# A change to a kernel

A Trainium2 kernel in raw Bass. Each change is traced through the code before it is run; then its result is given, and at the end why.

## The inputs

From the reference program:

~~~python
D_MODEL = 1024
BATCH = 1
SEQ = 1024
DEPTH = 1
DEC_BATCH = 8
DEC_SEQ = 8
PAST_LEN = 8192
PAGE_SIZE = 128
BRANCH_W = D_MODEL // 2
S5_W = BRANCH_W
S5_GROUP = 16
S5_GROUPS = S5_W // S5_GROUP
S5_STATE = 64
S5_DT_MIN = 1e-3
S5_DT_MAX = 1e-1
RWKV_W = BRANCH_W
RWKV_HEAD = 64
RWKV_HEADS = RWKV_W // RWKV_HEAD
DECAY_RANK = 64
ICLR_RANK = 64
GN_EPS = 64e-5
POOL_W = BRANCH_W
POOL_WINDOWS = (2, 4, 8, 16)
POOL_GROUPS = len(POOL_WINDOWS)
POOL_GW = POOL_W // POOL_GROUPS
POOL_BUF = max(POOL_WINDOWS) - 1
N_BRANCH = 3
RWKV_SHIFT_W = 3 * RWKV_W + DECAY_RANK + ICLR_RANK
IN_SIZES = (S5_W, S5_W, RWKV_SHIFT_W, RWKV_W, POOL_W, POOL_W, N_BRANCH * D_MODEL)
IN_W = sum(IN_SIZES)
IN_SPLITS = tuple(int(o) for o in np.cumsum(IN_SIZES)[:-1])
RWKV_SPLITS = tuple(int(o) for o in np.cumsum((RWKV_W, RWKV_W, RWKV_W, DECAY_RANK)))
NORM_EPS = 1e-6
kernel_name = "hybrid_s5_rwkv7_pool_gated_decoder_step"
~~~

The reference program's inputs, by name, type and shape:

~~~text
x_prompt: float32 [1, 1024, 1024]
x_sample: float32 [8, 8, 1024]
state_s5_re: float32 [1, 8, 32, 64]
state_s5_im: float32 [1, 8, 32, 64]
state_rwkv: float32 [1, 8, 8, 64, 64]
state_shift: float32 [1, 8, 1664]
state_pool: float32 [1, 8, 15, 512]
norm_pre: float32 [1, 1024]
norm_post: float32 [1, 1024]
w_in: float32 [1, 1024, 7296]
s5_lam_re: float32 [1, 32, 64]
s5_lam_im: float32 [1, 32, 64]
s5_log_dt: float32 [1, 32]
s5_b_re: float32 [1, 32, 64, 16]
s5_b_im: float32 [1, 32, 64, 16]
s5_c_re: float32 [1, 32, 16, 64]
s5_c_im: float32 [1, 32, 16, 64]
s5_d: float32 [1, 512]
s5_w_glu: float32 [1, 512, 512]
rwkv_mu: float32 [1, 1664]
rwkv_w0: float32 [1, 512]
rwkv_w_w2: float32 [1, 64, 512]
rwkv_a0: float32 [1, 512]
rwkv_w_a2: float32 [1, 64, 512]
rwkv_k_k: float32 [1, 512]
rwkv_k_a: float32 [1, 512]
rwkv_r_k: float32 [1, 8, 64]
rwkv_gn_w: float32 [1, 512]
rwkv_gn_b: float32 [1, 512]
pool_w: float32 [1, 4, 128, 128]
pool_scale: float32 [1, 512]
w_up_s5: float32 [1, 512, 1024]
w_up_rwkv: float32 [1, 512, 1024]
w_up_pool: float32 [1, 512, 1024]
w_o: float32 [1, 1024, 1024]
~~~

## The kernel

This version passes the check below. Parts that the changes do not touch are left out, as marked.

~~~python
from contextlib import ExitStack
import numpy as np
import concourse.bass as bass
from concourse import mybir
ALU = mybir.AluOpType
ACT = mybir.ActivationFunctionType
AX = mybir.AxisListType
F32 = mybir.dt.float32
F32R = mybir.dt.float32r
P = 128
D = 1024
KT = D // P
SEQ = 1024
NB, NS = 8, 8
NT = SEQ + NB * NS
W = 512
WB = W // P
H, HD = 8, 64
C = 64
RB = 13
G, GC = 32, 16
L5 = 8
J5 = NT // L5
JP = SEQ // L5
# ... lines 25 to 46 left out
class Chain:
    def __init__(self, eng, sem, base=0):
        self.eng, self.sem, self.base, self.n = eng, sem, base, 0
    def after(self, ins):
        ins.then_inc(self.sem, 1)
        self.n += 1
    def wait(self, back=0):
        self.eng.wait_ge(self.sem, self.base + (self.n - back))
# ... lines 55 to 57 left out
def phase_start(nc, io, e):
    with nc.semaphore("ident_made") as made, nc.semaphore("eps_made") as eps, nc.Block() as block:
# ... lines 60 to 67 left out
        def _(pool):
            pool.memset(e.ident, 0.0).then_inc(made, 1)
            pool.wait_ge(made, 1)
            pool.affine_select(out=e.ident, in_=e.ident, compare_op=ALU.not_equal, fill=1.0, base=0, pattern=[[-1, P]],
                               channel_multiplier=1).then_inc(made, 1)
# ... lines 73 to 78 left out
class Setup:
    def __init__(self, nc, io, e, ctx):
        sem = lambda n: nc.alloc_semaphore(name=n)
        self.io, self.e = io, e
        self.rows = ctx.enter_context(nc.sbuf_tensor("vec_rows", [NVEC, P], F32))
# ... lines 84 to 86 left out
        self.loaded, self.masks, self.flipped, self.made = sem("setup_loaded"), sem("setup_masks"), sem("setup_flipped"), sem("setup_made")
# ... lines 88 to 92 left out
        for name, (at, k) in VAT.items():
# ... lines 94 to 97 left out
    def gpsimd(self, pool, lo):
        e, masks = self.e, self.masks
        ch = Chain(pool, masks)
        def select(out, base, pattern, mult, fill=0.0, op=ALU.is_ge):
            ch.wait()
            ch.after(pool.affine_select(out=out, in_=out, compare_op=op, fill=fill, base=base,
                                        pattern=pattern, channel_multiplier=mult))
# ... lines 105 to 112 left out
        for h0 in (0, C):
            select(e.eye2[h0:h0 + C, :], 0, [[-1, C]], 1, 1.0, ALU.not_equal)
# ... lines 115 to 123 left out
        for h0 in (0, C):
            select(e.up_strict[h0:h0 + C, :], -1, [[1, C]], -1)
            select(e.up_incl[h0:h0 + C, :], 0, [[1, C]], -1)
            select(e.pair_st[h0:h0 + C, :].rearrange("p (q h) -> p q h", h=2)[:, :, 1], 0, [[-2, C // 2]], 1, -1.0, ALU.not_equal)
# ... lines 128 to 149 left out
    def vector(self, dve):
        e, ps, ps2, flipped, made = self.e, self.ps, self.ps2, self.flipped, self.made
        ch = Chain(dve, made)
# ... lines 153 to 156 left out
        at = VAT["k_a"][0]
        ch.after(dve.tensor_scalar(e.one_minus_ka[:, :], e.vec[:, at:at + 4], -1.0, 1.0, ALU.mult, ALU.add))
        ch.wait()
def phase_norm(nc, io, e):
    with ExitStack() as ctx:
        sem = lambda n: nc.alloc_semaphore(name=n)
        sb = lambda n, s, d=F32: ctx.enter_context(nc.sbuf_tensor(n, s, d))
# ... lines 164 to 168 left out
        sq_done, root_done, rs_done, xn_done, flipped, hi_done, lo_done = [sem(n) for n in (
# ... lines 170 to 293 left out
        at = 0
# ... lines 295 to 309 left out
class MakeParams:
    LOADS = 17
    def __init__(self, nc, io, ctx, room_a, room_b, room_c):
        sem = lambda n: ctx.enter_context(nc.semaphore(n))
        sb = lambda n, s, d=F32: ctx.enter_context(nc.sbuf_tensor(n, s, d))
# ... lines 315 to 317 left out
        at = 2 * G * GC
# ... lines 319 to 327 left out
        self.loaded, self.flipped, self.taken, self.angle, self.sines, self.chain, self.made = [sem("par_" + n) for n in (
            "loaded", "flipped", "taken", "angle", "sines", "chain", "made")]
    def sync(self, sp):
# ... lines 331 to 333 left out
        for half in range(2):
            hs = slice(HD * half, HD * half + HD)
# ... lines 336 to 365 left out
    def vector(self, dve):
        ch = Chain(dve, self.chain)
        tt, ts = dve.tensor_tensor, dve.tensor_scalar
# ... lines 369 to 414 left out
            ch.wait()
            ch.after(tt(wv[:, 0, q + 1, :], u1, u2, ALU.subtract))
            op(ts(wv[:, 1, q + 1, :], u3, 2.0, None, ALU.mult))
            if q >= 2:
                a, b = wv[:, 0, q + 1, :], wv[:, 1, q + 1, :]
                ch.after(tt(u1, a, a, ALU.mult))
                op(tt(u2, b, b, ALU.mult))
                op(tt(u3, u1, u2, ALU.add))
                op(ts(u3, u3, -0.5, 1.5, ALU.mult, ALU.add))
                ch.after(tt(a, a, u3, ALU.mult))
                op(tt(b, b, u3, ALU.mult))
        op(tt(m2, mag, mag, ALU.mult))
        op(tt(m2, m2, m2, ALU.mult))
        op(tt(v.mag8, m2, m2, ALU.mult))
        ch.after(dve.memset(pw[:, 0, 0, :], 1.0))
        ch.after(dve.memset(pw[:, 1, 0, :], 0.0))
        ch.after(dve.tensor_copy(pw[:, 0, 1, :], ar))
        op(dve.tensor_copy(pw[:, 1, 1, :], ai))
        t3 = lambda k, m: tmp[:, k * 256:k * 256 + m * G].rearrange("p (s g) -> p s g", s=m)
        m = 1
        while m < L:
            w = [pw[:, z, m:m + 1, :].to_broadcast((P, m, G)) for z in range(2)]
            x, y = pw[:, 0, 1:m + 1, :], pw[:, 1, 1:m + 1, :]
            for z, (a, b, o) in enumerate(((0, 1, ALU.subtract), (1, 0, ALU.add))):
                ch.after(tt(t3(0, m), x, w[a], ALU.mult))
                op(tt(t3(1, m), y, w[b], ALU.mult))
                op(tt(pw[:, z, m + 1:2 * m + 1, :], t3(0, m), t3(1, m), o))
            m *= 2
        ch.after(tt(u1, lr, lr, ALU.mult))
        op(tt(u2, li, li, ALU.mult))
        op(tt(den, u1, u2, ALU.add))
        ch.after(dve.reciprocal(den, den))
        op(ts(ar, ar, -1.0, None, ALU.add))
        for dst, (x, y, o) in ((cor, (lr, li, ALU.add)), (coi, (li, lr, ALU.subtract))):
            a_, b_ = (ar, ai)
            ch.after(tt(u1, a_ if o == ALU.add else b_, lr, ALU.mult))
            op(tt(u2, b_ if o == ALU.add else a_, li, ALU.mult))
            op(tt(u3, u1, u2, o))
            op(tt(dst, u3, den, ALU.mult))
        op(ts(braw[0:HD, 1], braw[0:HD, 1], -1.0, None, ALU.mult))
        gb = lambda x: x.rearrange("p (g o) -> p g o", o=1).to_broadcast((P, G, GC))
        ta, tb = (tmp[:, k * 512:(k + 1) * 512].rearrange("p (g c) -> p g c", g=G) for k in range(2))
        for z, o in enumerate((ALU.add, ALU.subtract)):
            ch.after(tt(ta, braw[:, z], gb(cor), ALU.mult))
            op(tt(tb, braw[:, 1 - z], gb(coi), ALU.mult))
            op(tt(bt[:, z], ta, tb, o))
        dve.sem_inc(self.made, 1)
FIRST_S5 = 14
PER_BATCH = 12
GB = G // WB
SUBS = [(0, 3), (3, 6), (6, 8)]
def later(b):
    return 1 if b < WB - 1 else 0
def phase_project(nc, io, e):
    blocks, R = FIRST_BLOCKS, RW
    n_it, L = len(blocks) // R, L5
    units = len(UNITS)
    with ExitStack() as ctx:
        sem = lambda n: nc.alloc_semaphore(name=n)
        sb = lambda n, s, d=F32: ctx.enter_context(nc.sbuf_tensor(n, s, d))
        wst, whi, wlo, w_loaded, hi_done, lo_done = e.wst, e.whi, e.wlo, e.w_loaded, e.w_hi, e.w_lo
        out, ps = e.proj_out, e.proj_ps
        Q = [ctx.enter_context(nc.psum_tensor(f"s5_ps{i}", [P, 512], F32)) for i in range(5)]
        stored = [sem(f"p_stored{i}") for i in range(R)]
        mm_done, ev_done, zero = e.p_mm, e.p_ev, sem("p_zero")
        es_flat, rot_flat, gsc_flat = e.s5_rooms
        es = es_flat[:, :].rearrange("p (z g n) -> p z g n", z=2, g=GB)
        rot = rot_flat[:, :].rearrange("p (z g j) -> p z g j", z=2, g=GB)
        gsc = gsc_flat[:, :].rearrange("p (g j) -> p g j", g=GB)
        par = e.par
        par.ps, par.c_ps = Q[0:2], Q[2:4]
        v = par.v
        dtab, toep = sb("s5_dtab", [P, GB, L + 1, GC]), sb("s5_toep", [P, GB, P])
        ebuf_flat = sb("s5_ebuf", [P, GB * L * GC])
        ebuf = ebuf_flat[:, :].rearrange("p (g s c) -> p g s c", g=GB, s=L)
        kt = ebuf_flat[0:GC, :].rearrange("p (g n) -> p g n", g=GB)
        rtmp = sb("rot_tmp", [P, 2, GB, JP // 2])
        u5, hprev, ycut = sb("s5_u", [P, GB, J5]), sb("s5_hprev", [P, GB, J5]), sb("s5_ycut", [P, GB, J5])
        xs, fin = sb("s5_x_sample", [P, G, NB]), sb("s5_fin", [P, G])
        ta_flat, t_b = sb("s5_ta", [P, 3 * 3 * JP]), sb("s5_tb", [P, 2, 3, JP])
# ... lines 495 to 507 stand in the diff
            return slice(GB * b, GB * b + GB)
        def sub(b, k):
            a, z = SUBS[k]
            return slice(a, z), z - a, 3 * b + k
        with nc.Block() as block:
            @block.sync
            def _(sp):
                def store(n):
                    sp.wait_ge(ev_done, LAST_UNIT[n] + 1)
                    if n < WB:
                        sp.dma_start(e.u5_scr[:, n], out[:, n % R, 1:1 + NT].rearrange("p (s j) -> p s j", s=L)).then_inc(stored[n % R], 16)
                    else:
                        sp.dma_start(e.scratch[blocks[n]], out[:, n % R, :]).then_inc(stored[n % R], 16)
                def store_last():
                    n, cut = len(blocks) - 1, 1 + CH[2][0]
                    for a, z, units_done in ((0, cut, units - 1), (cut, NT + 1, units)):
                        sp.wait_ge(ev_done, units_done)
                        sp.dma_start(e.scratch[blocks[n], :, a:z], out[:, n % R, a:z]).then_inc(stored[n % R], 16)
                def load_u5(b):
                    sp.wait_ge(stored[b % R], 16 * (b // R + 1))
                    if b:
                        sp.wait_ge(y_mm, 3 * b)
                    for s in range(L):
                        sp.dma_start(u5[GC * s:GC * s + GC, :, :], e.u5_scr.rearrange("(q c) b s j -> s c b q j", c=GC)[s][:, b]).then_inc(u5_loaded, 16)
                def load_toep(b):
                    sp.wait_ge(skip_in, 2 * (b + 1))
                    sp.wait_ge(toep_zeroed, 1)
                    for s in range(L):
                        sp.dma_start(toep[GC * s:GC * s + GC, :, GC * s:P], kt[:, :, 0:P - GC * s]).then_inc(toep_loaded, 16)
                def store_y(b):
                    sp.wait_ge(y_sb, 3 * (b + 1))
                    for t in range(L):
                        sp.dma_start(e.y5_scr.rearrange("(q c) b t j -> t c b q j", c=GC)[t][:, b], ycut[GC * t:GC * t + GC, :, :]).then_inc(y_st, 16)
                sp.dma_start(skip[:, :], io["s5_d"][0].rearrange("(g c) -> c g", c=GC), allow_slow_non_contiguous=True).then_inc(skip_loaded, 16)
                for n in range(len(blocks) + R):
                    if R <= n < len(blocks) + AHEAD:
                        sp.wait_ge(lo_done, n - R + 1)
                        load_w(sp, io, e, n)
                    if R <= n < len(blocks) + R - 1:
                        store(n - R)
                    if n >= 6 and n % 4 == 2 and (n - 6) // 4 < WB:
                        load_u5((n - 6) // 4)
                    if n >= 8 and n % 4 == 0 and (n - 8) // 4 < WB:
                        load_toep((n - 8) // 4)
                    if n >= 10 and n % 4 == 2 and (n - 10) // 4 < WB:
                        store_y((n - 10) // 4)
                store_last()
                for r in range(R):
                    sp.wait_ge(stored[r], 16 * n_it if r < R - 1 else 16 * (n_it + 1))
                sp.wait_ge(y_st, 16 * WB * L)
                sp.wait_ge(out_st, 64)
            @block.gpsimd
            def _(pool):
                ch = Chain(pool, ptab)
# ... lines 562 to 573 stand in the diff
                        pool.wait_ge(par.made, 1)
                        if b:
                            pool.wait_ge(hdone, 3 * b)
                        ch.after(pool.memset(rot[:, 0, :, 0:1], 1.0))
                        ch.after(pool.memset(rot[:, 1, :, 0:1], 0.0))
                    for q in range(first, last):
                        m = 1 << q
                        for z, (a, c, op) in enumerate(((0, 1, ALU.subtract), (1, 0, ALU.add))):
                            ta, tb = rtmp[:, 0, :, 0:m], rtmp[:, 1, :, 0:m]
                            ch.wait()
                            ch.after(pool.tensor_tensor(ta, rot[:, 0, :, 0:m], gb(v.wv[:, a, 3 + q, gr], m), ALU.mult))
                            ch.after(pool.tensor_tensor(tb, rot[:, 1, :, 0:m], gb(v.wv[:, c, 3 + q, gr], m), ALU.mult))
                            ch.wait()
                            ch.after(pool.tensor_tensor(rot[:, z, :, m:2 * m], ta, tb, op))
                    if last == 7:
                        ch.wait()
                        pool.sem_inc(rot_made, 1)
                def rotate_back(b):
                    for k in range(len(SUBS)):
                        gr, n, at = sub(b, k)
                        pool.wait_ge(scan, GB * b + gr.stop)
                        if at >= 2:
                            pool.wait_ge(hdone, at - 1)
                        pool.tensor_tensor(t_a[:, 1 + at % 2, 0:n, :], gsc[:, gr, :], rot[:, 0, gr, :], ALU.mult).then_inc(back, 1)
                for n in range(R, len(blocks) + 2):
                    if n < len(blocks) + AHEAD:
                        pool.wait_ge(hi_done, n + 1)
                        pool.tensor_tensor(wlo[n % R], wst[n % R], whi[n % R].bitcast(F32), ALU.subtract).then_inc(lo_done, 1)
                    b, at = divmod(n - 6, WB)
                    if n >= 6 and b < WB:
                        if at == 0:
                            rotations(b, 0, 5)
                        if at == 1:
# ... lines 607 to 619 stand in the diff
                    tq = tq_all[:, :].rearrange("p (s g c) -> p s g c", s=3, g=GB)
                    for s0 in range(0, count, 3):
                        some = range(s0, min(s0 + 3, count))
                        for s in some:
                            pb = [gb(v.pw[:, z, power(s), gr], GC) for z in range(2)]
                            ch.after(tt(dst[:, :, s, :], x[:, 0, gr], pb[0], ALU.mult))
                            ch.after(tt(tq[:, s - s0], x[:, 1, gr], pb[1], ALU.mult))
                        ch.wait()
                        for s in some:
                            ch.after(tt(dst[:, :, s, :], dst[:, :, s, :], tq[:, s - s0], o))
                        ch.wait()
                def tables(b):
                    gr = groups(b)
                    if b:
                        dve.wait_ge(toep_loaded, 16 * L * b)
                    table(ebuf, v.bt, gr, lambda s: L - 1 - s, L, ALU.add)
                    dve.sem_inc(etab, 1)
                    if b:
                        dve.wait_ge(y_mm, 3 * b)
                    table(dtab, v.cst, gr, lambda s: s, L + 1, ALU.subtract)
                    dve.sem_inc(dtab_made, 1)
                    if b == 0:
                        dve.wait_ge(skip_loaded, 16)
                    tt(skip_diag[:, :, :], e.ident[0:GC, 0:GC].rearrange("p (o c) -> p o c", o=1).to_broadcast((GC, GB, GC)),
                       skip[:, gr].rearrange("p (g o) -> p g o", o=1).to_broadcast((GC, GB, GC)), ALU.mult).then_inc(skip_in, 1)
                    dve.memset(hprev[:, :, 0:1], 0.0).then_inc(hz, 1)
                    dve.tensor_copy(hprev[:, :, JP:J5].rearrange("p g b -> p b g"), v.h0[:, 0, :, gr]).then_inc(hz, 1)
                    dve.wait_ge(k_sb, 2 * (b + 1))
                    dve.wait_ge(skip_in, 2 * b + 1)
                    tt(kt[:, :, 0:GC], kt[:, :, 0:GC], skip_diag[:, :, :], ALU.add).then_inc(skip_in, 1)
# ... lines 650 to 659 stand in the diff
                    ch.after(tt(hprev[:, gr, 1:JP], ta[:, 0:n, 0:JP - 1], t_b[:, 1, 0:n, 0:JP - 1], ALU.add))
                    ch.wait()
                    dve.sem_inc(hdone, 1)
                def forward(b, k):
                    gr, n, at = sub(b, k)
                    dve.wait_ge(x_mm, at + 1)
                    x, ix = (Q[z][:, 0:n * J5].rearrange("p (g j) -> p g j", g=n) for z in range(2))
                    ch.after(tt(t_a[:, 0, 0:n, :], x[:, :, 0:JP], rot[:, 0, gr, :], ALU.mult))
                    ch.after(tt(t_b[:, 0, 0:n, :], ix[:, :, 0:JP], rot[:, 1, gr, :], ALU.mult))
                    ch.after(dve.tensor_copy(xs[:, GB * b + gr.start:GB * b + gr.stop, :], x[:, :, JP:J5]))
                    ch.wait()
                    dve.sem_inc(x_used, 1)
                    ch.after(tt(t_a[:, 0, 0:n, :], t_a[:, 0, 0:n, :], t_b[:, 0, 0:n, :], ALU.subtract))
                    ch.wait()
                    for q, g in enumerate(range(gr.start, gr.stop)):
                        dve.tensor_tensor_scan(gsc[:, g, :], v.mag8[:, GB * b + g:GB * b + g + 1].to_broadcast((P, JP)), t_a[:, 0, q, :], 0.0,
                                               ALU.mult, ALU.add).then_inc(scan, 1)
                    dve.wait_ge(scan, GB * b + gr.stop)
                for b in range(WB):
                    tables(b)
                    for k in range(len(SUBS)):
                        forward(b, k)
                        if k:
                            rotate_back(b, k - 1)
                    rotate_back(b, len(SUBS) - 1)
                ab = [v.pw[:, z, L:L + 1, :].to_broadcast((P, NB, G)) for z in range(2)]
                ch.after(tt(fa, v.h0[:, 0], ab[0], ALU.mult))
                ch.after(tt(fb, v.h0[:, 1], ab[1], ALU.mult))
                ch.wait()
                ch.after(tt(fa, fa, fb, ALU.add))
                ch.wait()
                ch.after(tt(snew, fa, xs[:, :, :].rearrange("p g b -> p b g"), ALU.add))
                ch.wait()
                dve.sem_inc(fins, 2)
            @block.tensor
            def _(pe):
                def project(u):
                    n, c = UNITS[u]
                    at, w = CH[c]
                    if c == 0:
                        pe.wait_ge(lo_done, n + 1)
                    pe.wait_ge(ev_done, u - 2)
                    for k in range(KT):
                        mm = split_mm(pe, ps[u % R][:, 0:w], whi[n % R][:, k], wlo[n % R][:, k], e.h_hi[:, k, at:at + w],
                                      e.h_lo[:, k, at:at + w], k == 0, k == KT - 1)
                    mm.then_inc(mm_done, 1)
                def flip(b, h):
                    if h:
                        pe.wait_ge(es_sb, 2 * b + 1)
                    elif b:
                        pe.wait_ge(k_sb, 2 * b)
                    pe.wait_ge(etab, b + 1)
                    for g in range(4):
                        mm = pe.transpose(Q[4][:, g * P:(g + 1) * P], ebuf[:, 4 * h + g, :, :].rearrange("p s c -> p (s c)"), e.ident)
                    mm.then_inc(eflip, 1)
                def kernels(b, h):
                    if h:
                        pe.wait_ge(k_sb, 2 * b + 1)
                    else:
                        pe.wait_ge(es_sb, 2 * b + 2)
                    pe.wait_ge(dtab_made, b + 1)
                    for g in range(4):
                        mm = pe.matmul(Q[4][0:GC, g * P:(g + 1) * P], v.bt[:, 0, GB * b + 4 * h + g, :],
                                       dtab[:, 4 * h + g, 0:L, :].rearrange("p t c -> p (t c)"), start=True, stop=True)
                    mm.then_inc(kmm, 1)
                def inputs(b, k):
                    gr, n, at = sub(b, k)
                    if k == 0:
                        pe.wait_ge(u5_loaded, 16 * L * (b + 1))
                        pe.wait_ge(es2_sb, 4 * (b + 1))
                        if b == 0:
                            pe.wait_ge(par.taken, 4)
                    if at:
                        pe.wait_ge(x_used, at)
                    for z in range(2):
# ... lines 735 to 748 stand in the diff
                        pe.wait_ge(toep_loaded, 16 * L * (b + 1))
                        pe.wait_ge(hz, 2 * (b + 1))
                    if at:
                        pe.wait_ge(y_sb, at)
                    pe.wait_ge(hdone, at + 1)
                    for q, g in enumerate(range(gr.start, gr.stop)):
                        o = Q[3][:, q * J5:(q + 1) * J5]
                        pe.matmul(o, toep[:, g, :], u5[:, g, :], start=True, stop=False)
                        mm = pe.matmul(o, dtab[:, g, 1:L + 1, :].rearrange("p t c -> p (t c)"), hprev[:, g, :], start=False, stop=True)
                    mm.then_inc(y_mm, 1)
                def s5(b, at):
                    if at in (3, 4):
                        flip(b, at - 3)
                    if at in (5, 6):
# ... lines 763 to 770 stand in the diff
                        outputs(b - 1, 2)
                def final_states():
                    pe.wait_ge(fins, 2)
                    pe.transpose(Q[0][0:G, 0:P], fin[:, :], e.ident).then_inc(finflip, 1)
                    for q in range(2):
                        mm = pe.transpose(Q[1][:, q * P:(q + 1) * P], snew[:, 4 * q:4 * q + 4, :].rearrange("p b g -> p (b g)"), e.ident)
                    mm.then_inc(finflip, 1)
                for u in range(R, units):
                    if u == units - 1:
                        final_states()
                    project(u)
                    if u == R:
                        par.tensor(pe, e)
                    if u >= FIRST_S5:
                        s5(*divmod(u - FIRST_S5, PER_BATCH))
            @block.scalar
            def _(act):
                def split(n):
                    act.wait_ge(w_loaded[n % R], 16 * (n // R + 1))
                    act.activation(whi[n % R], wst[n % R], ACT.Copy).then_inc(hi_done, 1)
                def take(u):
                    n, c = UNITS[u]
                    at, w = CH[c]
                    if c == 0:
                        act.wait_ge(stored[n % R], 16 * (n // R))
                    act.wait_ge(mm_done, u + 1)
                    if n < WB:
                        act.activation(chunked(out[:, n % R, 1:1 + NT], at, w), by_time(ps[u % R][:, 0:w]), ACT.Copy).then_inc(ev_done, 1)
                    else:
                        act.activation(out[:, n % R, 1 + at:1 + at + w], ps[u % R][:, 0:w], ACT.Copy).then_inc(ev_done, 1)
                def take_es(b, h):
                    r = slice(4 * h, 4 * h + 4)
                    act.wait_ge(eflip, 2 * b + h + 1)
                    if h == 0 and b:
                        act.wait_ge(x_mm, 3 * b)
                    act.activation(es[:, 0, r, :], Q[4][:, :].rearrange("p (g n) -> p g n", g=4), ACT.Copy).then_inc(es_sb, 1)
                    act.wait_ge(es_sb, 2 * b + h + 1)
                    act.activation(es[:, 1, r, 0:HD], es[:, 0, r, HD:P], ACT.Copy, scale=-1.0).then_inc(es2_sb, 1)
                    act.activation(es[:, 1, r, HD:P], es[:, 0, r, 0:HD], ACT.Copy).then_inc(es2_sb, 1)
# ... lines 810 to 815 stand in the diff
                        act.wait_ge(y_st, 16 * L * b)
                    act.wait_ge(y_mm, at + 1)
                    act.activation(ycut[:, gr, :], Q[3][:, 0:n * J5].rearrange("p (g j) -> p g j", g=n), ACT.Copy).then_inc(y_sb, 1)
                def s5(b, at):
                    if at in (3, 4):
# ... lines 821 to 826 stand in the diff
                        take_y(b - 1, 2)
                act.wait_ge(zero, R)
                for u in range(R, units):
                    if u == units - 1:
                        act.wait_ge(finflip, 2)
                        act.activation(fin_rows[:, :], Q[0][0:G, 0:P], ACT.Copy).then_inc(fin_sb, 1)
                        act.activation(s_rows[:, :, :], Q[1][:, 0:2 * P].rearrange("p (q n) -> p q n", q=2), ACT.Copy).then_inc(fin_sb, 1)
                        act.wait_ge(fin_sb, 2)
                        for z, name in enumerate(("re", "im")):
                            zs = slice(HD * z, HD * z + HD)
                            act.dma_start(e.outs["p_s5_" + name][0, 0], fin_rows[:, zs]).then_inc(out_st, 16)
                            act.dma_start(e.outs["s_s5_" + name][0].rearrange("b g n -> (b g) n").rearrange("(q p) n -> p q n", p=P), s_rows[:, :, zs]).then_inc(out_st, 16)
                    take(u)
                    if u == 6:
                        par.scalar(act)
                    if u >= FIRST_S5:
                        s5(*divmod(u - FIRST_S5, PER_BATCH))
                    if u in LAST_UNIT and LAST_UNIT.index(u) + R < len(blocks) + AHEAD:
                        split(LAST_UNIT.index(u) + R)
FILL_BLOCKS = ([B_S5Z + b for b in range(4)] + [B_RWZ + b for b in range(4)] + [B_PLZ + b for b in range(4)]
               + [B_GATE + b for b in range(24)])
PIECES = 4
BEFORE = {"turn": 5, "A": 8, "T": 10, "X0": 12, "XT0": 14, "X1": 16, "XT1": 18, "X2": 20, "XT2": 22, "X3": 24, "XT3": 26,
          "X4": 28, "XT4": 28, "Z0": 30, "W0": 30, "S0": 32, "Z1": 33, "W1": 33, "S1": 35, "O": 36, "lora": 37, "ssq": 40,
          "ON": 42, "end": 48}
BEFORE_SAMPLE = {"turn": 8, "A": 16, "T": 24}
HEAD = {"lora": 12, "ssq": 20, "end": 24}
N_FILL = len(FILL_BLOCKS)
N_PIECES = N_FILL * 3 * PIECES
N_UNITS = N_FILL * 3
GLU0 = N_UNITS
UP0 = N_UNITS + 3 * WB
def pieces(i, stage_name):
    at = HEAD["end"] + i * BEFORE["end"]
    if i < TILES:
        return at + BEFORE[stage_name]
    return min(N_PIECES, at + BEFORE_SAMPLE.get(stage_name, N_PIECES))
UP_WEIGHTS = ("w_up_s5", "w_up_rwkv", "w_up_pool")
UPS = [(br, m, c) for br in range(3) for m in range(KT) for c in range(3)]
N_UP = len(UPS)
PAIR = 6
POOL_AT = (8, 10, 13, 14)
XY = 4
OUT_AT = 2 * KT
PROD = [((1, 2), 0), ((3, 5), 0), ((3, 5), 1), ((4, 0), 0)]
XB, TXB, XTB = (1, 2), (3, 5), (4, 0)
class Tile:
    def __init__(self, e, i, prompt):
        self.i, self.prompt = i, prompt
        self.T = P if prompt else NB * NS
        self.halves = (0, 1) if prompt else (0,)
        self.turned = slice(0, P) if prompt else slice(C, P)
        self.levels = 5 if prompt else 2
        self.strict = e.up_strict if prompt else e.s_strict
        self.incl = e.up_incl if prompt else e.s_incl
        self.keep = e.keep_p if prompt else e.keep_s
        self.step = C if prompt else NS
    def fv(self, t):
        return t[:, 0:4 * self.T].rearrange("p (b t) -> p b t", b=4)
def phase_rwkv(nc, io, e):
    with ExitStack() as ctx:
        sem = lambda n: nc.alloc_semaphore(name=n)
        sb = lambda n, s, d=F32: ctx.enter_context(nc.sbuf_tensor(n, s, d))
        wst, whi, wlo, stage = e.fw, e.fw_hi, e.fw_lo, sb("f_out", [P, 3, CH[0][1]])
        fps = [ctx.enter_context(nc.psum_tensor(f"f_ps{i}", [P, 512], F32)) for i in range(2)]
        fw_loaded = [sem(f"fw_loaded{i}") for i in range(2)]
        f_stored = [sem(f"f_stored{i}") for i in range(3)]
        fw_hi, fw_lo, f_mm, f_free = sem("fw_hi"), sem("fw_lo"), sem("f_mm"), sem("f_bank_free")
        tiles = ExitStack()
        sb = lambda n, s, d=F32: tiles.enter_context(nc.sbuf_tensor(n, s, d))
        raw, feats = sb("raw", [P, RB, P + 1]), sb("beta_kappa_rho", [P, 3, 4 * P])
        pm_all = sb("pm", [P, 2 * RB * P + 3 * P])
        pms = [pm_all[:, n * RB * P:(n + 1) * RB * P].rearrange("p (r t) -> p r t", t=P) for n in range(2)]
        fm = lambda n: sb(n, [P, 4 * P])[:, :]
        tw = sb("tw", [64, P])
        sg, av, cs, pr, pi, kk0, sq, nr, kk, kf, bonus, y_tile = (fm(n) for n in (
            "sg", "a_bC", "cs", "decay_prod", "decay_inv", "kk0_b", "sq_alpha", "norm_kC", "kk", "kf_gsq", "rk_bonus", "y_tile"))
        bb, bC, kC, alpha, bt = kk0, av, nr, sq, bonus
        beta, kappa, rho = (feats[:, n] for n in range(3))
        heads3 = lambda n: sb(n, [P, H, HD])[:, :, :]
# ... lines 907 to 914 left out
        gsq, on = kf.rearrange("p (h k) -> p h k", h=H), xm
# ... lines 916 to 924 left out
        sb = lambda n, s, d=F32: ctx.enter_context(nc.sbuf_tensor(n, s, d))
# ... lines 926 to 955 left out
        (y5_loaded, w5_loaded, z5_loaded, gelu, u_made, out5, hi5, lo5, r_prod, r_hi, r_lo, gated, summed, m_hi, m_lo,
         t_loaded, flip_old, flip, tails, taken, stored, p_ready, p_chain, p_mm, p_out, p_hi, p_lo) = [sem("e_" + n) for n in (
             "y5_loaded", "w5_loaded", "z5_loaded", "gelu", "u_made", "out5", "hi5", "lo5", "r_prod", "r_hi", "r_lo", "gated", "summed",
             "m_hi", "m_lo", "t_loaded", "flip_old", "flip", "tails", "taken", "stored", "p_ready", "p_chain", "p_mm", "p_out", "p_hi", "p_lo")]
        (wo_split, wo_made, gp_loaded, o_mm, o_sq, o_s1_done, o_root_done, o_rs, o_normed, o_summed) = [sem("o_" + n) for n in (
            "w_hi", "w_lo", "g_loaded", "mm", "sq", "s1_done", "root_done", "rs", "normed", "summed")]
        wo_loaded = [sem(f"o_w_loaded{i}") for i in range(2)]
        xr_loaded, yo_stored = [sem(f"o_x_loaded{i}") for i in range(XY)], [sem(f"o_y_stored{i}") for i in range(XY)]
        out_tiles = [(t * P, P if t < TILES else NB * NS) for t in range(TILES + 1)]
        yz_loaded = [sem(f"e_yz_loaded{i}") for i in range(2)]
        g_loaded = [sem(f"e_g_loaded{i}") for i in range(3)]
        ux_loaded = [sem(f"e_ux_loaded{i}") for i in range(2)]
# ... lines 968 to 970 left out
        Q = [ctx.enter_context(nc.psum_tensor(f"q{i}", [P, 512], F32)) for i in range(6)]
        ev = {n: sem("r_" + n) for n in (
            "raw_loaded", "pm", "shift", "tanh", "lora_mm", "gates", "sq", "ssq_mm", "floor", "root", "cs", "decay", "kf", "feat",
            "bonus", "turned", "turned_sb", "prod_mm", "t_init", "tm_mm", "tm_sb", "prod_sb", "abm", "abm0", "x_mm", "x_sb",
            "tx_mm", "tmn", "xt_mm", "ttn", "y_mm", "y_sb", "z0_mm", "w_sb", "tw_mm", "nz_sb", "s1_mm", "s_sb", "o0_mm",
# ... lines 976 to 997 left out
        with nc.Block() as block:
# ... lines 999 to 1142 left out
            def _(act):
# ... lines 1144 to 1185 left out
                def body(t):
# ... lines 1187 to 1206 left out
                    evacuate("turn")
                    for q, bank in enumerate((4, 5, 0)):
                        act.wait_ge(ev["turned"], i * 3 + (q + 1))
                        if t.prompt:
                            d, rows = (vt, bCt, kCt)[q], slice(0, P)
                        else:
                            d, rows = (vz, kCs, kCs)[q], (slice(0, T), slice(T, P), slice(0, T))[q]
# ... lines 1214 to 1218 left out
                    for n in range(t.levels):
                        evacuate(f"X{n}")
                        for q in range(2):
                            act.wait_ge(ev["x_mm"], level_at(t, n, q))
                            act.activation(xm[t.turned, 4 * q:4 * q + 4], q4(XB[q])[t.turned], ACT.Copy).then_inc(ev["x_sb"], 1)
                    act.wait_ge(ev["y_mm"], i + 1)
                    act.activation(yk[t.turned], Q[3][t.turned, :].rearrange("p (h k) -> p h k", h=H), ACT.Copy).then_inc(ev["y_sb"], 1)
# ... lines 1226 to 1229 left out
                    for c in t.halves:
                        evacuate(f"W{c}")
                        rows = slice(C * c, C * c + C) if t.prompt else slice(T, P)
                        tw_ = Q[3][:, :].rearrange("p (h k) -> p h k", h=H)
                        if t.prompt:
                            act.wait_ge(ev["tw_mm"], i * 2 + (c + 1))
                            other = slice(C * (1 - c), C * (1 - c) + C)
# ... lines 1237 to 1412 left out
            def _(dve):
                ch_sem = sem("r_vec_chain")
                ch = Chain(dve, ch_sem)
                tt = dve.tensor_tensor
                def shift(t, part):
# ... lines 1418 to 1428 left out
                    elif part < 3:
                        rs = (slice(0, 7), slice(7, RB))[part - 1]
# ... lines 1431 to 1480 left out
                def body(t):
# ... lines 1482 to 1495 left out
                    rows, rs = slice(0, T), t.turned
# ... lines 1497 to 1504 left out
                    for n, (dst, m) in enumerate(((ak, t.strict), (rk, t.incl), (rb, t.incl)), 1):
                        to = rows
                        if n == 3 and not t.prompt:
                            dst, to = rk, slice(T, P)
                        dve.wait_ge(ev["prod_mm"], i * 4 + (3, 3, 4)[n - 1])
                        ch.after(tt(half(dst[to], 0), prod(n, 0, to), mb(m, to), ALU.mult))
                        tt(half(dst[to], 1), prod(n, 1, to), mb(m, to), ALU.mult).then_inc(ev["prod_sb"], 1)
# ... lines 1512 to 1515 left out
                    for n in range(t.levels):
                        for q in range(2):
                            hs = slice(4 * q, 4 * q + 4)
# ... lines 1519 to 1523 left out
                    for c in t.halves:
                        dve.wait_ge(ev["y_sb"], i + 1)
                        if t.prompt:
                            rc = slice(C * (1 - c), C * (1 - c) + C)
# ... lines 1528 to 1637 left out
                pch = Chain(dve, p_chain)
# ... lines 1639 to 1701 left out
                def out_rows(t):
# ... lines 1703 to 1710 left out
                    for h in range(2):
                        d = slice(512 * h, 512 * h + 512)
# ... lines 1713 to 1783 left out
            def _(pe):
                mm_ = pe.matmul
                one = dict(start=True, stop=True)
                def sample_state():
# ... lines 1788 to 1793 left out
                    for r, bank in enumerate((0, 3, 4, 5)):
                        for q in range(8):
                            for par in (0, 1):
                                h0 = slice(HD * par, HD * par + HD)
# ... lines 1798 to 1865 left out
                def out_mm(t, h, k):
                    at, n = out_tiles[t]
                    d = slice(512 * h, 512 * h + 512)
# ... lines 1869 to 1933 left out
                def body(t):
                    i, fv, T = t.i, t.fv, t.T
                    def fill(stage_name):
# ... lines 1937 to 1940 left out
                    fill("turn")
                    if not t.prompt:
                        pe.wait_ge(ev["s0_sb"], 4)
                    for q, (bank, src) in enumerate(((4, None), (5, bC), (0, kC))):
                        if q == 1:
                            fill("A")
# ... lines 1947 to 1955 left out
                    for n, (l, r_) in enumerate(((beta, alpha), (kappa, alpha), (kappa, rho), (beta, rho))):
# ... lines 1957 to 1959 left out
                        def product(to, z):
                            for b in range(4):
                                for c in t.halves:
                                    for par in (0, 1):
                                        h0 = slice(HD * par, HD * par + HD)
                                        mm = mm_(Q[banks[par]][C * to[c]:C * to[c] + C, (4 * z + b) * C:(4 * z + b + 1) * C], fv(l)[h0, b, C * c:C * c + C],
# ... lines 1966 to 1970 left out
                    fill("T")
                    pe.wait_ge(ev["t_init"], i + 1)
                    for q in range(2):
                        for h in range(4 * q, 4 * q + 4):
                            for c in t.halves:
                                hc, ho = (slice(C * k, C * k + C) for k in (1 - c, c))
                                mm = mm_(Q[XB[q]][ho, (h % 4) * C:(h % 4 + 1) * C], tt_[hc, h, :], e.ident[hc, hc], **one)
                        mm.then_inc(ev["tm_mm"], 1)
                    for n in range(t.levels):
                        fill(f"X{n}")
# ... lines 1981 to 1985 left out
                        for q in range(2):
# ... lines 1987 to 1993 left out
                            mm.then_inc(ev["x_mm"], 1)
                        if n == 0:
                            pe.wait_ge(ev["prod_sb"], i * 3 + 3)
                        if last:
# ... lines 1998 to 2002 left out
                            mm.then_inc(ev["y_mm"], 1)
                        fill(f"XT{n}")
# ... lines 2005 to 2017 left out
                    def by_state(c, co, l, s, banks):
                        for b in range(4):
                            for par in (0, 1):
                                h0 = slice(HD * par, HD * par + HD)
                                mm = mm_(Q[banks[par]][C * co:C * co + C, b * HD:(b + 1) * HD], fv(l)[h0, b, C * c:C * c + C], s[h0, b, :], **one)
                        return mm
                    def to_state(c, l, r, fresh):
                        for b in range(4):
                            for par in (0, 1):
                                h, rows = 2 * b + par, slice(C * c, C * c + C)
# ... lines 2028 to 2030 left out
                    if t.prompt:
                        for c in t.halves:
                            fill(f"Z{c}")
                            s = (s_a, s_b)[c]
                            if c == 0:
# ... lines 2036 to 2040 left out
                                pe.wait_ge(ev["y_sb"], i + 1)
# ... lines 2042 to 2048 left out
                            fill(f"W{c}")
# ... lines 2050 to 2053 left out
                            fill(f"S{c}")
                            pe.wait_ge(ev["nz_sb"], i * 2 + (c + 1))
                            to_state(c, bCt, nz, False).then_inc(ev["s1_mm"], 1)
                        fill("O")
# ... lines 2058 to 2066 left out
                        fill("lora")
                        lora(after)
                        fill("ssq")
                        norms(after)
                    else:
                        fill("Z0")
# ... lines 2073 to 2075 left out
                        for b in range(4):
                            for x in range(NB):
                                for par in (0, 1):
                                    h0 = slice(HD * par, HD * par + HD)
# ... lines 2080 to 2084 left out
                        for z, bank in enumerate((2, 4)):
                            for b in range(4):
                                of = zo[:, z, b * NB:(b + 1) * NB, :].rearrange("p q s -> p (q s)")
                                if z == 0:
                                    mm_(Q[bank][T:P, b * P:(b + 1) * P], of, e.ident, **one)
                                else:
                                    mm = pe.transpose(Q[bank][0:T, b * P:(b + 1) * P], of, e.ident)
# ... lines 2092 to 2094 left out
                        pe.wait_ge(ev["y_sb"], i + 1)
# ... lines 2096 to 2135 left out
                    fill("ON")
# ... lines 2137 to 2140 left out
                    if t.prompt:
                        fill("end")
# ... lines 2143 to 2168 left out
def build(nc, io, outs):
# ... lines 2170 to 2176 left out
    with ExitStack() as ctx:
        sb = lambda n, s, d=F32: ctx.enter_context(nc.sbuf_tensor(n, s, d))
# ... lines 2179 to 2182 left out
        with ExitStack() as rctx:
# ... lines 2184 to 2208 left out
            with ExitStack() as pctx:
# ... lines 2210 to 2214 left out
                e.s5_rooms = [sbp(n, [P, k]) for n, k in (("s5_es", 2 * GB * P), ("s5_rot", 2 * GB * JP), ("s5_scan", GB * JP))]
# ... lines 2216 to 2301 left out
~~~

## The check

Each version is built for the chip and then run in the instruction-level simulator with its race detector on. The run must end, and the outputs must be finite and agree with the reference within bounds. A version can fail by a data race, a semaphore race, a deadlock, NaN or inf, wrong values, a read of memory that it has not written, or a refusal by the build. The simulator fills memory that was never written with NaN and refuses most reads of bytes that still belong to an earlier tile. The race detector takes semaphore waits and drains, with what follows from them, as order. Queue order serves between TensorE's matmuls and transposes, except in the row-tile case below; on another engine it does not order a compute instruction's write after an earlier compute instruction's read, whatever the distance. It also counts as data races, when nothing orders them, two engines on one PSUM bank and 32-partition quadrant, reads included; two matmuls from different row tiles of one tiling mode into one bank and quadrant; and two Pool instructions in which different Q7 cores both read or both write the same 16 partitions, the cores being counted from each operand's start partition. A wait on an engine's compute instruction covers its earlier compute instructions. Most reads of SBUF or PSUM bytes last written under another tensor's name are refused, padding included.

## Change 1, to the kernel above

~~~diff
--- before.py
+++ after.py
@@ -495,13 +495,13 @@
         t_a = ta_flat[:, :].rearrange("p (n g j) -> p n g j", n=3, g=3)
         snew, fa, fb = (ta_flat[:, n * NB * G:(n + 1) * NB * G].rearrange("p (b g) -> p b g", g=G) for n in range(3))
         tq_all = sb("t5_tmp", [P, 3 * GB * GC])
-        perm = sb("s5_perm", [P, P])
+        half_turn, sign = sb("s5_half_turn", [P, 2, 3 * JP]), sb("s5_sign", [P, 1])
         skip, skip_diag = sb("s5_skip", [GC, G]), sb("s5_skip_diag", [GC, GB, GC])
         fin_rows, s_rows = sb("s5_fin_rows", [G, P]), sb("s5_s_rows", [P, 2, P])
-        (etab, dtab_made, eflip, es_sb, es2_sb, kmm, k_sb, skip_loaded, skip_in, toep_zeroed, toep_loaded, u5_loaded, rot_made, permd,
-         x_mm, x_used, scan, back, i_mm, hz, hdone, y_mm, y_sb, y_st, fins, finflip, fin_sb, out_st, chain, ptab) = [sem("s5_" + n) for n in (
+        (etab, dtab_made, eflip, es_sb, es2_sb, kmm, k_sb, skip_loaded, skip_in, toep_zeroed, toep_loaded, u5_loaded, rot_made, sign_made,
+         x_mm, x_used, scan, back, swapped, hz, hdone, y_mm, y_sb, y_st, fins, finflip, fin_sb, out_st, chain, ptab) = [sem("s5_" + n) for n in (
              "etab", "dtab_made", "eflip", "es_sb", "es2_sb", "kmm", "k_sb", "skip_loaded", "skip_in", "toep_zeroed", "toep_loaded",
-             "u5_loaded", "rot_made", "permd", "x_mm", "x_used", "scan", "back", "i_mm", "hz", "hdone", "y_mm", "y_sb", "y_st", "fins",
+             "u5_loaded", "rot_made", "sign_made", "x_mm", "x_used", "scan", "back", "swapped", "hz", "hdone", "y_mm", "y_sb", "y_st", "fins",
              "finflip", "fin_sb", "out_st", "chain", "ptab")]
         gb = lambda x, m: x.rearrange("p (g o) -> p g o", o=1).to_broadcast((P, GB, m))
         def groups(b):
@@ -562,12 +562,6 @@
                 for r in range(R):
                     pool.memset(out[:, r, 0:1], 0.0).then_inc(zero, 1)
                 pool.memset(toep[:, :, :], 0.0).then_inc(toep_zeroed, 1)
-                pc = Chain(pool, permd)
-                pc.after(pool.memset(perm[:, :], 0.0))
-                for base, fill in ((HD, 1.0), (-HD, -1.0)):
-                    pc.wait()
-                    pc.after(pool.affine_select(out=perm[:, :], in_=perm[:, :], compare_op=ALU.not_equal, fill=fill, base=base,
-                                                pattern=[[-1, P]], channel_multiplier=1))
                 def rotations(b, first, last):
                     gr = groups(b)
                     if first == 0:
@@ -607,13 +601,14 @@
                             rotations(b, 5, 7)
                         if at == 3:
                             rotate_back(b)
-                pool.wait_ge(permd, 3)
                 pool.wait_ge(lo_done, len(blocks) + AHEAD)
             @block.vector
             def _(dve):
                 ch = Chain(dve, chain)
                 tt = dve.tensor_tensor
                 dve.memset(e.s_a[:, :, :], 0.0)
+                dve.memset(sign[0:HD], -1.0).then_inc(sign_made, 1)
+                dve.memset(sign[HD:P], 1.0).then_inc(sign_made, 1)
                 par.vector_take(dve)
                 par.vector(dve)
                 def table(dst, x, gr, power, count, o):
@@ -650,10 +645,12 @@
                     dve.wait_ge(rot_made, b + 1)
                 def rotate_back(b, k):
                     gr, n, at = sub(b, k)
-                    dve.wait_ge(i_mm, at + 1)
-                    ig = Q[2][:, 0:n * JP].rearrange("p (g j) -> p g j", g=n)
+                    dve.wait_ge(swapped, 32 * (at + 1))
+                    if at == 0:
+                        dve.wait_ge(sign_made, 2)
+                    ig = half_turn[:, at % 2, 0:n * JP].rearrange("p (g j) -> p g j", g=n)
                     ta = t_a[:, 1 + at % 2]
-                    ch.after(tt(t_b[:, 1, 0:n, :], ig, rot[:, 1, gr, :], ALU.mult))
+                    ch.after(dve.scalar_tensor_tensor(out=t_b[:, 1, 0:n, :], in0=ig, scalar=sign[:, 0:1], in1=rot[:, 1, gr, :], op0=ALU.mult, op1=ALU.mult))
                     ch.wait()
                     dve.wait_ge(back, at + 1)
                     ch.after(tt(fin[:, GB * b + gr.start:GB * b + gr.stop], ta[:, 0:n, JP - 1], t_b[:, 1, 0:n, JP - 1], ALU.add))
@@ -735,14 +732,6 @@
                         for q, g in enumerate(range(gr.start, gr.stop)):
                             mm = pe.matmul(Q[z][:, q * J5:(q + 1) * J5], es[:, z, g, :], u5[:, g, :], start=True, stop=True)
                     mm.then_inc(x_mm, 1)
-                def turn(b, k):
-                    gr, n, at = sub(b, k)
-                    if at == 0:
-                        pe.wait_ge(permd, 3)
-                    pe.wait_ge(scan, GB * b + gr.stop)
-                    if at:
-                        pe.wait_ge(hdone, at)
-                    pe.matmul(Q[2][:, 0:n * JP], perm[:, :], gsc[:, gr, :].rearrange("p g j -> p (g j)"), start=True, stop=True).then_inc(i_mm, 1)
                 def outputs(b, k):
                     gr, n, at = sub(b, k)
                     if k == 0:
@@ -763,8 +752,6 @@
                         kernels(b, at - 5)
                     if at in (7, 8, 9):
                         inputs(b, at - 7)
-                    if 0 <= at - 8 - later(b) < 3:
-                        turn(b, at - 8 - later(b))
                     if 0 <= at - 9 - later(b) < 3:
                         outputs(b, at - 9 - later(b))
                     if at == 0 and b and later(b - 1):
@@ -810,6 +797,13 @@
                 def take_kernels(b, h):
                     act.wait_ge(kmm, 2 * b + h + 1)
                     act.activation(kt[:, 4 * h:4 * h + 4, :], Q[4][0:GC, :].rearrange("p (g n) -> p g n", g=4), ACT.Copy).then_inc(k_sb, 1)
+                def swap(b, k):
+                    gr, n, at = sub(b, k)
+                    act.wait_ge(scan, GB * b + gr.stop)
+                    if at >= 2:
+                        act.wait_ge(hdone, at - 1)
+                    for to, of in ((slice(0, HD), slice(HD, P)), (slice(HD, P), slice(0, HD))):
+                        act.dma_start(half_turn[to, at % 2, 0:n * JP].rearrange("p (g j) -> p g j", g=n), gsc[of, gr, :]).then_inc(swapped, 16)
                 def take_y(b, k):
                     gr, n, at = sub(b, k)
                     if k == 0 and b:
@@ -821,6 +815,8 @@
                         take_es(b, at - 3)
                     if at in (5, 6):
                         take_kernels(b, at - 5)
+                    if at in (8, 9, 10):
+                        swap(b, at - 8)
                     if 0 <= at - 9 - later(b) < 3:
                         take_y(b, at - 9 - later(b))
                     if at == 0 and b and later(b - 1):
~~~

### Trace

1. The diff, hunk by hunk.
   - Declarations: `perm` [P,P] goes. `half_turn` [P, 2, 3*JP] and `sign` [P,1] come. Semaphores `permd` and `i_mm` become `sign_made` and `swapped`.
   - Pool: the memset and two `affine_select` that built `perm` go, and so does the final `pool.wait_ge(permd, 3)`.
   - DVE start: two memsets write `sign[0:HD]` = -1 and `sign[HD:P]` = 1, each raising `sign_made`.
   - DVE `rotate_back`: it waits on `swapped` at `32 * (at + 1)` and reads `half_turn[:, at % 2]` instead of Q[2], through `scalar_tensor_tensor`.
   - PE: `turn` and its call go.
   - ACT: `swap(b, k)` issues two DMAs from `gsc` to `half_turn`, each +16 on `swapped`. It is called at at = 8, 9, 10.

2. Values. The old matrix had +1 where 64 + p - m = 0, so output m >= 64 took gsc[m-64]. It had -1 where p = m + 64, so output m < 64 took -gsc[m+64]. The new DMAs put rows 64..127 in rows 0..63 and rows 0..63 in rows 64..127, with sign -1 below and +1 above. The product with `rot[:, 1]` is the same quantity.

3. Shapes and legality. JP = 128. SUBS gives n = 3, 3, 2, so 384, 384 and 256 floats per partition. `half_turn` has 384 per slot. Both sides of each DMA are [64, n, 128] with partitions in dim 0 and a contiguous last dim, and the dtype is F32 on both, so no cast. DMA from SBUF to SBUF on the ACT queue is plain HWDGE. In the DVE instruction, in0, in1, the scalar and the output are all in SBUF from partition 0, so their quadrants are equal. SBUF grows by 3072 + 4 - 512 = 2564 bytes per partition before padding. The total cannot be formed from the printed lines.

4. `sign`: is it written before it is read? Two DVE memsets raise `sign_made` to 2, and `if at == 0: dve.wait_ge(sign_made, 2)` precedes the first read. The Trainium skill's Vector page says that the DRAIN after each op does not make a same-engine read after write safe; the check takes a semaphore wait as order, and this is one. Closed.

5. Does `swap` read finished scans? `scan` rises once per group. swap(0,0) waits 3, swap(0,1) waits 6, swap(0,2) waits 8, swap(3,2) waits 32. All increments are from DVE instructions in order. The source rows are complete.

6. Is a `half_turn` slot still being read when it is refilled? at = 2 reuses slot 0 and waits `hdone >= 1`, raised after rotate_back(0) ends with `ch.wait()` and `dve.sem_inc(hdone, 1)`. at = 7 waits hdone 6, that is rotate_back(5), the same slot 1. at = 11 waits 10, rotate_back(9). Closed, provided `hdone` implies that the old DMAs had landed, which rests on the `swapped` wait.

7. Progress. At at = 8, ACT waits for scan 3, which needs x_mm 1 from PE inputs(0,0) at at = 7, plus rot_made from Pool. DVE's order is forward 0, forward 1, rotate_back 0, forward 2, rotate_back 1, rotate_back 2. forward 1 needs x_mm 2 from PE's at = 8, and PE does not wait on the swaps there. swap(0,2) at at = 10 waits hdone 1, which needs swap 0 (already issued) and `back` 1 from Pool. For b = 3, `later` is 0: take_y(3,0) runs at at = 9, behind y_mm, which needs hdone 10 and hence the swap issued at at = 8. R and UNITS are left out, so the exact Pool stage cannot be counted. The printed order shows no cycle.

8. `gsc` overwrite by the next block: forward(1,0) writes gsc groups 0..2 while DMAs of swap(0,0) might read them. DVE reaches it only after rotate_back(0,2), whose wait is `swapped >= 96`. By then three swaps, 6 DMAs x 16 = 96, have been issued and swap(1,0) cannot have been, since it needs scan 11. At 96 all of block 0 has landed. Closed.

9. What can meet `swapped >= 32` in rotate_back(0,0)? Swap 0 supplies 16 + 16. Can swap 1 be in flight by then?
   - swap(0,1) waits only `scan >= 6`; its at is 1, so `if at >= 2` adds no wait.
   - scan 6 comes from forward(0,1), which DVE runs before rotate_back(0,0) and which does not touch `swapped`.
   - Between at = 8 and at = 9, ACT runs take(u), behind mm_done from PE. PE at at = 8 does inputs(0,1), which waits on x_used only. outputs(0,0), the first PE wait on hdone, comes at at - 9 - 1 = 0, that is at = 10.
   
   So nothing makes swap 1 wait for the landing of swap 0. Four DMAs, worth 64, can be outstanding while DVE waits for 32.

10. Does the common ACT queue order them? The Trainium skill's DMA page says completion is not FIFO per issuing engine, and that two in-flight DMAs sharing a semaphore can let a wait pass before the earlier one has fully landed; it asks for one semaphore per in-flight slot. Here 64-partition copies use 16 engines each. Increments from swap 1 on fast engines can stand in for missing ones of swap 0. The count 32 can be 16 + 15 + 1, with rows of `half_turn[:, 0]` unwritten when DVE reads them.

11. Middle and last trips. swap(0,2) needs hdone 1 and scan 8. DVE's forward(0,2) precedes rotate_back(0,1), so swaps 1 and 2 overlap at the wait for 64. rotate_back(0,2) waits 96 with nothing later in flight, hence exact. In block 3, swap 9 (320) overlaps swap 10, and swap 10 (352) overlaps swap 11; only 384 is exact. Two of every three waits are ambiguous.

12. Is this ambiguity the habit of the other DMA semaphores here? `stored[n % R]` and `w_loaded[n % R]` have one semaphore per slot. `u5_loaded` is shared, but load_u5(b) for b > 0 first waits `y_mm >= 3 * b`, and PE took 16*L*b before those matmuls. `toep_loaded` similarly: load_toep(1) waits skip_in 4, after DVE's own wait on toep_loaded 128 in tables(1). `out_st` is waited at its full total of 64. So those counts are exact, and `swapped` alone mixes slots 0 and 1.

13. Remaining removals. Pool's `permd` waits went together with the chain. PE's waits on `scan` and `hdone` in `turn` protected only Q[2]. outputs keeps its own `pe.wait_ge(hdone, at + 1)`. No other printed line needed Q[2] after the parameters. Closed.

14. Weighing. Values, shapes, signs, slot reuse and progress hold. The fault is `dve.wait_ge(swapped, 32 * (at + 1))` with the next swap's increments unordered against it, first at at = 0. The stale read of `half_turn` is its consequence and would be named a data race if the detector reported the bytes first. The ambiguous wait is met earlier, at the semaphore itself. A pass would need DMAs of one queue to count as completing in order, which the Trainium skill denies. The forecast is a semaphore race on `swapped`.

Verdict before the run: it fails with a semaphore race (chance of passing: 12 in 100).

### Result

The version failed with a semaphore race.

~~~text
SemaphoreRace: Activation (I-4001) increments semaphore 155:s5_swapped from 32 to 48 and is not ordered after DVE (I-1661)'s wait for it >= 32, which can be met by Activation (I-3996) (incremented it to 16), Activation (I-3997) (incremented it to 32) and also by Activation (I-3997) (incremented it to 32) and this update: on hardware the wait may pass after either.
~~~

## Trying a fix

Step 9 found this fault: I-3996 and I-3997 are swap(0,0)'s DMAs, I-4001 is swap(0,1)'s first, and I-1661 is DVE's wait for 32. The repair must land swap(0,0) before I-4001; a wait in `swap` covers all twelve swaps without another semaphore.

~~~diff
--- before.py
+++ after.py
@@ -801,4 +801,6 @@
                     gr, n, at = sub(b, k)
                     act.wait_ge(scan, GB * b + gr.stop)
+                    if at:
+                        act.wait_ge(swapped, 32 * at)
                     if at >= 2:
                         act.wait_ge(hdone, at - 1)
~~~

Each swap now starts after all earlier swaps have landed, so its increments follow every increment that DVE's wait counts, up to 384. ACT waits only for DMAs it has already issued, so this adds no cycle. No tensor or semaphore is added. Slot reuse still rests on `hdone`. What remains is a second fault hidden by the first, such as an ordering that the removed `turn` supplied; none shows in the printed lines. Chance of passing: 88 in 100.

The patched version passed the check.

The run confirms the forecast and named no second fault; the patched version was not run on a chip. The patch closes the fault but adds more order than needed: `act.wait_ge(swapped, 32 * at)` holds ACT until the earlier swap has landed, so the DMAs of the two `half_turn` slots can no longer be in flight together. The try's "must land" is too strict: one semaphore per slot, waited at its own count, would also do, because from at = 2 on a swap waits on `hdone` until DVE has passed its wait for that slot. The slots and the rest of the change stay.

## Why change 1 failed

The deciding rule is in the Trainium skill's DMA page: two DMAs in flight on one semaphore can satisfy a wait before the earlier has landed. Before the change, `turn` raised `i_mm` once per in-order matmul, and after `pe.wait_ge(hdone, at)` for every at above 0, so no later increment could stand in. A chip could read stale `half_turn` rows (not run).

The trace in hindsight. The forecast before the first run was right, and for the reported cause, in steps 9 and 10. Two steps are false. Step 13 says the waits in `turn` "protected only Q[2]"; `pe.wait_ge(scan, GB * b + gr.stop)` also ordered PE's read of `gsc` after the scans. The `swap` code repeats that wait, so nothing is lost. Step 14 says that slot reuse holds, but the proviso of step 6 fails: if the wait for 32 passes early, `hdone` can reach 1 before swap(0,0) has landed, and swap(0,2) can then write slot 0 beside it. The added wait closes this too. Step 7 left the exact stage count open because `UNITS` and `R` are left out; the pass of the patched version shows that this order of swaps completes in the simulator, even with the added wait. It also settles that the SBUF total, which step 3 could not form, fits.

To carry over. When an engine's in-order result is replaced by DMAs, check for each wait whether a later DMA on the same semaphore can already be in flight; if so, give each slot its own semaphore and refill a slot only after the wait for its last fill, or issue the next DMAs only after the wait or after the earlier ones have landed.
